# A change to a kernel

A Trainium2 kernel in Tile. Each change is traced through the code before it is run; then its result is given, and at the end why.

## The inputs

From the reference program:

~~~python
D_MODEL = 1024
BATCH = 1
SEQ = 512
DEPTH = 1
GRID_W = 64
CTX_LEN = 256
NORM_EPS = 1e-6
N_MOD = 6
NA_HEADS = 16
NA_HEAD_DIM = 64
NA_WIDTH = NA_HEADS * NA_HEAD_DIM
NA_KH = 8
NA_KW = 16
ROPE_BASE = 10000.0
SSD_WIDTH = 2 * D_MODEL
SSD_HEAD_DIM = 64
SSD_HEADS = SSD_WIDTH // SSD_HEAD_DIM
SSD_GROUPS = 4
SSD_STATE = 128
SSD_CONV = 5
SSD_CHUNK = 128
SSD_XBC = SSD_WIDTH + 2 * SSD_GROUPS * SSD_STATE
N_EXPERTS = 16
EXPERT_FF = 2048
EC_CAPACITY_FACTOR = 2
IN_COLS = 3 * NA_WIDTH + SSD_WIDTH + SSD_XBC + 2 * SSD_HEADS + 2 * D_MODEL
DEPTH_2 = 2
HEAD_DIM = 64
N_HEADS = D_MODEL // HEAD_DIM
N_HEADS_A = N_HEADS // 4
N_HEADS_B = N_HEADS // 4
N_HEADS_C = N_HEADS - N_HEADS_A - N_HEADS_B
WIDTH_A = N_HEADS_A * HEAD_DIM
WIDTH_B = N_HEADS_B * HEAD_DIM
WIDTH_C = N_HEADS_C * HEAD_DIM
DIFF_DIM = HEAD_DIM // 2
ROPE_THETA = 500000.0
ROPE_FRACTION = 4
Q_BLOCK = 128
MOBA_BLOCK = 256
MOBA_TOPK = 3
MOBA_Q_CHUNK = 32
SW_BLOCK = 128
CONV_WIDTH = 3
EPS = 1e-6
def setup_inputs(seed=0):
    out = dict(first_inputs(seed))
    for name, value in second_inputs(seed + 1).items():
        if name != "x":
            out[name + "_2"] = value
    return out
def setup_inputs(seed=0):
    import zlib
    import numpy as np
    out = dict(_drawn_inputs(seed))
    spreads = {}
    factors = {'norm_post_ffn': 7.358,
     'na_rpb': 8.0,
     'ssd_d_skip': 3.347,
     'g_mix_2': 3.477,
     'lambda_k1_2': 4.677,
     'lambda_q2_2': 3.232,
     'lambda_k2_2': 3.15,
     'g_diff_2': 5.768,
     'g_ffn_2': 3.087,
     'conv_b_2': 5.911,
     'g_final_2': 2.839}
    for name, (base, spread) in spreads.items():
        noise = np.random.default_rng([zlib.crc32(name.encode()), seed]).standard_normal(out[name].shape)
        drawn = base * np.exp(spread * noise) if base else spread * noise
        out[name] = jnp.asarray(drawn.astype(out[name].dtype))
    for name, factor in factors.items():
        out[name] = (out[name] * factor).astype(out[name].dtype)
    return out
~~~

## The kernel

This version passes the check below. Parts that the changes do not touch are left out, as marked.

~~~python
import math
from contextlib import ExitStack
import numpy as np
import concourse.bass as bass
import concourse.tile as tile
from concourse import mybir
F32 = mybir.dt.float32
F32R = mybir.dt.float32r
I32 = mybir.dt.int32
AF = mybir.ActivationFunctionType
ALU = mybir.AluOpType
AX = mybir.AxisListType
# ... lines 13 to 49 left out
    for kind, (hd, h) in enumerate(((64, 8), (32, 4))):
# ... lines 51 to 58 left out
    mult = (dist <= 128).astype(int) + (dist % 4 == 0) + (dist % 16 == 0)
# ... lines 60 to 102 left out
class Stream:
    def __init__(self, kb, pool, raw_bufs, pair_bufs, raw_k=4):
        self.kb, self.nc, self.pool, self.raw_k = kb, kb.nc, pool, raw_k
# ... lines 106 to 123 left out
    def add(self, u):
# ... lines 125 to 135 left out
        last = {}
        for i, s in enumerate(u.steps):
            last[s[0]] = i
        u.last = {}
# ... lines 140 to 143 left out
    def pump(self, force=False):
        nc = self.nc
        moved = True
        while moved:
# ... lines 148 to 160 left out
            while (not self.stop and self.pair_i < len(self.pair_q) and self.pair_live < self.pair_max
                   and self.pair_q[self.pair_i][0] < self.raw_i
                   and (force or self.raw_q[self.pair_q[self.pair_i][0]][4] + self.wait <= self.count)):
                ri, k, kn, key, nco, lastk = self.pair_q[self.pair_i]
# ... lines 165 to 169 left out
                src = raw[:, k:k + kn, :nco]
# ... lines 171 to 182 left out
    def low(self):
        if self.rest is None:
            return
        key, eng, src, wh, wl, kn, nco, ri = self.rest
# ... lines 187 to 253 left out
class KB:
    def __init__(self, tc, A, out):
        self.tc, self.nc, self.A, self.out = tc, tc.nc, A, out
        self.ps_es = None
        self.rot = []
    def warm(self, tag, n, after=None):
        ps = self.bank([128, 512], F32, tag, "warm")
# ... lines 261 to 264 left out
    def banks(self, **n):
# ... lines 266 to 269 left out
        self.ps_pool = self.ps_es.enter_context(
            self.tc.tile_pool(name="psum", bufs=1, space=PSUM, reuse_waits="tile"))
    def bank(self, shape, dt, tag, name):
        if tag == "g" and self.rot:
            self.rot.append(self.rot.pop(0))
            tag = self.rot[-1]
        return self.ps_pool.tile(shape, dt, tag=tag, name=name, bufs=self.ps_n[tag])
    def mm3(self, ps, l, lh, r, rh, first, last, skip=False):
        nc = self.nc
        nc.tensor.matmul(ps, l, r, start=first, stop=False, skip_group_check=skip)
        nc.tensor.matmul(ps, l, rh, start=False, stop=False, skip_group_check=skip)
        nc.tensor.matmul(ps, lh, r, start=False, stop=last, skip_group_check=skip)
    def group_b(self, u, c0, acts, n, evac, tag="g", kc=8, k0=0, p0=0):
# ... lines 283 to 293 left out
        ps = {}
# ... lines 295 to 308 left out
    def group_a(self, u, acts, ncols, evac, tag="g", kc=8, p0=0):
# ... lines 310 to 327 left out
        V, w = self.nc.vector, self.nw[h]
# ... lines 329 to 337 left out
    def norm_turn(self, h, tags, between=(), each=None):
        nc = self.nc
        between = list(between)
# ... lines 341 to 390 left out
    def angles(self, pool):
        nc, V = self.nc, self.nc.vector
        self.trig = pool.tile([128, T], F32, name="trig")
        fr = pool.tile([12, 1], F32, name="freq")
        nc.scalar.dma_start(fr, self.A["freq"])
        tl = lambda nm, tag: pool.tile([128, T], F32, tag=tag, bufs=2, name=nm)[:12]
        pi = pool.tile([128, T], I32, tag="tmp", bufs=2, name="posi")[:12]
        nc.scalar.dma_start(pi, bc_rows(self.A["pos"], T, 12))
        a, n, nh, nl = tl("a", "yh"), tl("n", "yh"), tl("nh", "yl"), tl("nl", "yl")
        big = 1.5 * 2.0 ** 23
        V.tensor_copy(a, pi)
        V.tensor_scalar(a, a, fr, None, op0=ALU.mult)
        def rnd(dst, src, scale):
            V.tensor_scalar(dst, src, scale, None, op0=ALU.mult)
            V.tensor_scalar(dst, dst, big, None, op0=ALU.add)
            V.tensor_scalar(dst, dst, -big, None, op0=ALU.add)
        rnd(n, a, 1 / (2 * math.pi))
        rnd(nh, n, 1 / 2048)
        V.scalar_tensor_tensor(nl, nh, -2048.0, n, op0=ALU.mult, op1=ALU.add)
        rest, parts = 2 * math.pi, []
        for bits in (8, 19, 30):
            q = math.floor(rest * 2 ** bits) / 2 ** bits
            parts.append(q)
            rest -= q
        for q in parts + [rest]:
            V.scalar_tensor_tensor(a, nh, -2048.0 * q, a, op0=ALU.mult, op1=ALU.add)
            V.scalar_tensor_tensor(a, nl, -q, a, op0=ALU.mult, op1=ALU.add)
        lim = 3.1415925
        V.tensor_scalar(a, a, lim, -lim, op0=ALU.min, op1=ALU.max)
        V.scalar_tensor_tensor(n, a, -1.0, a, op0=ALU.mult, op1=ALU.min)
        V.tensor_scalar(n, n, math.pi / 2, None, op0=ALU.add)
        nc.scalar.activation(self.trig[32:44], a, AF.Sin)
        nc.scalar.activation(self.trig[:12], n, AF.Sin)
    def rsqrt(self, v, n, pool, bufs=2):
# ... lines 425 to 428 left out
    def rsqrt_ops(self, v, n, pool, bufs=2, tag=None):
        V = self.nc.vector
# ... lines 431 to 476 left out
def first_block(kb, es, after):
    nc, tc, A = kb.nc, kb.tc, kb.A
    V, S, G, P = nc.vector, nc.scalar, nc.gpsimd, nc.tensor
    keep = es.enter_context(tc.tile_pool(name="keep", bufs=1))
    ident = keep.tile([128, 128], F32, name="ident")
    S.dma_start(ident, A["ident"])
    kb.ident = ident
# ... lines 484 to 486 left out
    kb.st = st
    kb.banks(g=2, s=2, t=1, m=2, o=1)
    PS = kb
# ... lines 490 to 530 left out
    for t in (4, 5, 0, 1, 2, 3):
        src = A["x"][128 * t:128 * t + 128] if t < 4 else A["ctx"][128 * (t - 4):128 * (t - 4) + 128]
# ... lines 533 to 565 left out
        ps = PS.bank([128, 512], F32, "gsm"[n % 3], "xTp")
# ... lines 567 to 582 left out
    def modulate(v, src, hi, lo, each):
        def scale(k):
            V.tensor_scalar(src[:, k], src[:, k], gsc[:, v, k:k + 1], shc[:, v, k:k + 1], op0=ALU.mult, op1=ALU.add)
# ... lines 586 to 598 left out
    px = pxx.enter_context(tc.tile_pool(name="px", bufs=1, reuse_waits="tile"))
# ... lines 600 to 605 left out
    def conv(ps, n, ch, acc, first=True, rest=True):
# ... lines 607 to 616 left out
        ps = []
# ... lines 618 to 637 left out
    def dt_ops(t0, nt):
# ... lines 639 to 644 left out
        def turn():
            b["t"] = PS.bank([128, 512], F32, "m", "dtn")[:, :n]
            for t in range(nt):
                P.transpose(b["t"][:, 64 * t:64 * t + 64], dtT[:, 128 * (t0 + t):128 * (t0 + t) + 128], ident[:64, :64])
            tt(th(xr), th(b["t"]), dtb[:, None, :].to_broadcast([128, nt, 64]), op=ALU.add)
# ... lines 650 to 707 left out
    def ctx_states(g):
        xd = {}
        def turn(t):
            ps = PS.bank([128, 512], F32, "tm"[t], "xn")
            for j in range(4):
                P.transpose(ps[:, 128 * j:128 * j + 128], xcs[g][:, j, 128 * t:128 * t + 128], ident)
            for dr in range(2):
                hd = dr * 32 + 8 * g
                xd[dr, t] = pc2.tile([128, 512], F32, tag="xd", bufs=4, name="xd")
                V.tensor_tensor(hv(xd[dr, t]), hv(ps), bch(ddc[:, t, hd:hd + 8]), op=ALU.mult)
# ... lines 718 to 727 left out
    def ada_load2(i):
        ada_t[i] = px.tile([128, 4, 512], F32, tag="aw", bufs=3, name="aw2")
        c0 = 2048 + 2048 * (i // 8)
# ... lines 731 to 772 left out
    kb.rot = ["g", "s"]
# ... lines 774 to 860 left out
    kb.rot = []
# ... lines 862 to 892 left out
    def na_s(i):
# ... lines 894 to 910 left out
        if not b:
# ... lines 912 to 916 left out
            for lo in (False, True):
                for m in range(2):
                    r = slice(64 * m, 64 * m + 64) if lo else slice(0, 128)
                    q, k = e["q"][r, m], e["kl"][r] if lo else e["k"][:, m]
                    P.matmul(u["ps"][m][:, 256:], q[:, T:], k[:, T:], start=False, stop=lo,
                             skip_group_check=True)
# ... lines 923 to 932 left out
            p_ = pv.tile([128, 512], F32, tag="P", bufs=4, name="P")
            view = lambda a: a[:, o:].rearrange("p (a k) -> p a k", a=nb)
            V.tensor_tensor_reduce(out=view(p_), in0=view(u["ps"][s]), in1=mask_ap(n, s, b), scale=-0.125, scalar=3e38,
                                   op0=ALU.add, op1=ALU.min, accum_out=neg)
# ... lines 937 to 961 left out
    def na_pv(i):
# ... lines 963 to 968 left out
        for x in (2, 3, 0, 1):
            for s in range(2):
                c0 = 128 * (n % 2) + 64 * s
# ... lines 972 to 980 left out
                P.matmul(ov, l, pt_[:, 128 * x:128 * x + 128], start=b == 0 and x == 2, stop=x == 1,
                         skip_group_check=True)
# ... lines 983 to 990 left out
    def bc_unit(g):
# ... lines 992 to 1003 left out
        def nat_b():
# ... lines 1005 to 1008 left out
            S.activation(e["bn"], ps, AF.Copy)
# ... lines 1010 to 1012 left out
    def xs_unit(g):
        u = Unit([([(0, A["w_in"][512 * i:512 * i + 512, OXBC + 512 * g:OXBC + 512 * g + 512])], 4) for i in range(2)], 512)
        e = SG[g]
        def ev(j):
            def f(ps):
# ... lines 1018 to 1020 left out
                if j == 3:
                    S.activation(e["xs"], e["xs"], AF.Silu)
# ... lines 1023 to 1026 left out
    def gate_early(n, pool, tag):
        u = Unit([([(0, A["w_in"][512 * i:512 * i + 512, OG + 512 * n:OG + 512 + 512 * n])], 4) for i in range(2)], 512)
        def ev(j):
            def f(ps):
                t_ = pool().tile([128, T], F32, tag=tag, bufs=2, name="gate")
                S.activation(t_, ps, AF.Tanh, scale=0.5)
# ... lines 1033 to 1093 left out
    S.activation(ah, acs[:, 0:4], AF.Copy)
    V.tensor_tensor(al, acs[:, 0:4], ah.bitcast(F32), op=ALU.subtract)
    nv = nat.rearrange("p dg c h -> p c dg h")
    for i, s_ in enumerate((ah.bitcast(F32), al, ah.bitcast(F32), al)):
        V.tensor_copy(nv[:, :, :, 8 * i:8 * i + 8], s_.rearrange("p c (dg h) -> p c dg h", h=8))
    def z_unit(g):
        u = Unit([([(0, A["w_in"][512 * i:512 * i + 512, OZ + 512 * g:OZ + 512 * g + 512])], 4) for i in range(2)], 512)
        e = SG[g]
        def ev(j):
            def f(ps):
                t_ = p2.tile([128, T], F32, tag="th", bufs=2, name="th")
                uu = e["xs"][:, j]
                S.activation(t_, ps, AF.Tanh, scale=0.5)
# ... lines 1107 to 1125 left out
    def ssd_pre(g):
# ... lines 1127 to 1133 left out
        for dr in range(2):
            tp = PS.bank([128, 512], F32, "m", "natT")
            P.transpose(tp[:, :128], nat[:, 4 * dr + g].rearrange("p c h -> p (c h)"), ident)
# ... lines 1137 to 1139 left out
            S.activation(ts, tp[:, :128], AF.Copy)
            V.tensor_scalar(lt, tp[:, :128], sel[:, 16:17], sel[:, 17:18], op0=ALU.mult, op1=ALU.add)
            LR.append((lt, rh))
            def rows(hs, ts=ts, rh=rh):
                for h in hs:
                    S.activation(rh[:, h], ts, AF.Identity, scale=sel[:, h:h + 1], bias=sel[:, 8 + h:9 + h])
            for i in range(4):
                e["rows"].append(lambda i=i, f=rows: f((2 * i, 2 * i + 1)))
        for i in range(8):
            st.defer(RW[0] + RW[1] * i, lambda: e["rows"] and e["rows"].pop(0)())
    def ssd_core(g, fill):
        e = SG[g]
        hd = [dr * 32 + 8 * g for dr in range(2)]
# ... lines 1153 to 1156 left out
        def state_xd(dr, c):
            xd = p2.tile([128, 512], F32, tag="xd", bufs=2, name="xd")
            G.tensor_tensor(hv(xd), hv(xdt[dr][:, c]), bch(dte[:, c, hd[dr]:hd[dr] + 8]), op=ALU.mult)
            pre[dr, c] = xd
        def state_hm(dr, c):
            hm = p2.tile([128, 512], F32, tag="hm", bufs=1, name="hm")
            G.tensor_tensor(hv(hm), hv(hst[dr][c]), bch(cdec[:, c, hd[dr]:hd[dr] + 8]), op=ALU.mult)
            pre["hm"] = hm
        def state(dr, c):
            sp = PS.bank([128, 512], F32, "m", "stp")
            P.matmul(sp, e["bn"][:, 128 * c:128 * c + 128], pre.pop((dr, c)), start=True, stop=True)
            n = c + 1 if dr == 0 else c - 1
            hst[dr][n] = p2.tile([128, 512], F32, tag=f"h{dr}", bufs=2 if dr == 0 else 4, name="h")
            V.tensor_tensor(hst[dr][n], pre.pop("hm"), sp, op=ALU.add)
        state_hm(1, 3)
        for c in (3, 2, 1, 0):
            ps = PS.bank([128, 512], F32, "t", "xn")
            for j in range(4):
                P.transpose(ps[:, 128 * j:128 * j + 128], e["xs"][:, j, 128 * c:128 * c + 128], ident)
            for dr in (1, 0):
                V.tensor_tensor(hv(xdt[dr][:, c]), hv(ps), bch(dtv[:, c, hd[dr]:hd[dr] + 8]), op=ALU.mult)
# ... lines 1178 to 1188 left out
        while e["rows"]:
            e["rows"].pop(0)()
        Y = {}
        def cb(c):
            ps = PS.bank([128, 512], F32, "m", "cb")
            tk = slice(128 * c, 128 * c + 128)
# ... lines 1195 to 1199 left out
        def decay(c, dr):
            for hh in range(2):
# ... lines 1202 to 1205 left out
                S.activation(ps, ps, AF.Relu, scale=-1.0)
                S.activation(m.rearrange("p h l -> p (h l)"), ps, AF.Exp, scale=-1.0)
                V.tensor_tensor(m, m, Y[c]["cb"][:, dr, None, :].to_broadcast([128, 4, 128]), op=ALU.mult)
                Y[c]["m"][dr, hh] = m
        def off(c):
            tt = []
            tk = slice(128 * c, 128 * c + 128)
            for dr in range(2):
# ... lines 1214 to 1216 left out
                V.tensor_tensor(hv(t_), hv(ps), bch(Eac[:, c, hd[dr]:hd[dr] + 8]), op=ALU.mult)
                tt.append(t_)
            G.tensor_tensor(tt[0], tt[0], tt[1], op=ALU.add)
            Y[c]["off"] = tt[0]
        def diag(c, dr):
# ... lines 1222 to 1224 left out
            for h in range(8):
                r0 = 64 * (h % 2)
                P.matmul(y[r0:r0 + 64, 128 * (h // 2):128 * (h // 2) + 128], xdt[dr][:, c, 64 * h:64 * h + 64],
                         Y[c]["m"].get((dr, h // 4))[:, h % 4], start=dr == 0 and h < 2, stop=False, skip_group_check=True)
        def close(c):
            y = Y[c]["y"]
            for j in range(4):
                P.matmul(y[:, 128 * j:128 * j + 128], Y[c]["off"][:, 128 * j:128 * j + 128], ident, start=False, stop=True,
                         skip_group_check=True)
# ... lines 1234 to 1265 left out
    def gate_unit(n, dst, c0):
        u = Unit([([(0, A["w_in"][512 * i:512 * i + 512, c0 + 512 * n:c0 + 512 * n + 512])], 4) for i in range(2)], 512)
# ... lines 1268 to 1300 left out
    kb.banks(g=4, t=2, m=2)
# ... lines 1302 to 1307 left out
    p3b = p3x.enter_context(tc.tile_pool(name="p3b", bufs=1, reuse_waits="tile"))
# ... lines 1309 to 1315 left out
    def load():
        if todo:
            n, k = key = todo.pop(0)
            loads[key] = t_ = p3b.tile([128, T], F32, tag="ld", bufs=4, name="ld")
            (nc.sync if n == "o" and k < 4 else S).dma_start(t_, sp_na[k] if n == "o" else sp_y[k // 4, :, k % 4])
    def split(src, nm, pool):
        hi, lo = (pool.tile([128, T], F32R, tag="act", bufs=16 if pool is not p3b else 22, name=nm + c) for c in "hl")
        S.activation(hi, src, AF.Copy)
        V.tensor_tensor(lo, src, hi.bitcast(F32), op=ALU.subtract)
        return hi, lo
    def o_prep(k):
        if k:
            load()
        oa[k] = split(loads.pop(("o", k)), "o", p3b)
    def y_prep(k):
        load()
        t_ = loads.pop(("y", k))
        V.scalar_tensor_tensor(t_, t_, cols[:, 80 + k:81 + k], RB[:, k // 4], op0=ALU.mult, op1=ALU.mult)
        ya[k] = split(t_, "y", py if k < 8 else p3b)
# ... lines 1335 to 1339 left out
    def col2():
        for p_, j0, dst, b in ((0, 2, sh2, 32), (1, 0, gs2, 40)):
            ps = PS.bank([128, 512], F32, "t", "c2")
            for m in range(4):
                P.transpose(ps[:, 128 * m:128 * m + 128], mod[:, p_, 128 * m:128 * m + 128], ident)
# ... lines 1345 to 1349 left out
        ps = PS.bank([128, 512], F32, "m", "shw")
# ... lines 1351 to 1355 left out
    def branch_unit(w, r0, n, acts, ev):
        u = Unit([([(0, A[w][r0 + 512 * i:r0 + 512 * i + 512, 512 * n:512 * n + 512])], 4) for i in range(2)], 512)
        for j in range(4):
            kb.group_b(u, 128 * j, acts, T, lambda ps, j=j: ev(4 * n + j, ps))
        return st.add(u)
    def out_unit(n):
        u = Unit([([(0, A["w_out"][512 * i:512 * i + 512, 512 * n:512 * n + 512])], 4) for i in range(2)], 512)
        def ev(t):
            def f(ps):
                S.activation(mix[:, t, 512 * n:512 * n + 512], ps, AF.Copy)
# ... lines 1366 to 1373 left out
        V.tensor_tensor(U_[k], U_[k], ps, op=ALU.mult)
    def ev_s(half):
        def f(k, ps):
# ... lines 1377 to 1380 left out
            else:
# ... lines 1382 to 1384 left out
                S.activation(hi, t_, AF.Copy)
# ... lines 1386 to 1406 left out
    py = yx.enter_context(tc.tile_pool(name="py", bufs=1, side="right", reuse_waits="tile"))
# ... lines 1408 to 1423 left out
    px = rx.enter_context(tc.tile_pool(name="px", bufs=1, side="right", reuse_waits="tile"))
# ... lines 1425 to 1458 left out
    def x1_chain(t, us):
        v = pr.tile([128, 3], F32, tag="v3", bufs=2, name="v3")
        n = len(us)
        for i, u in enumerate(us):
            V.tensor_copy(v[:, i:i + 1], late_q.pop(u))
# ... lines 1464 to 1468 left out
        if t is not None:
            for c in range(2 if t == 3 else 1):
                o = slice(512 * c, 512 * c + 512) if t == 3 else slice(0, D)
                V.scalar_tensor_tensor(mix[:, t, o], mix[:, t, o], r[:, n - 1:n], R1[:, o], op0=ALU.mult, op1=ALU.mult)
                (V if t == 3 else G).tensor_tensor(X[:, t, o], X[:, t, o], mix[:, t, o], op=ALU.add)
        return {u: r[:, i:i + 1] for i, u in enumerate(us)}
    def logits(u, r):
        V.scalar_tensor_tensor(aff[:, u], logit[u][:, :16], r, shw, op0=ALU.mult, op1=ALU.add)
    def halves(u, r, pool):
        S.activation(hh[:, u], X[:, u], AF.Copy, scale=r)
        if pool:
            S.activation(mix[:, u], X[:, u], AF.Copy, scale=r)
# ... lines 1481 to 1496 left out
    def router(t):
        hT = [pr.tile([128, 512], F32, tag="hT", bufs=4, name="hT") for _ in range(2)]
        hTs[t] = hT
        for i in range(2):
            ps = PS.bank([128, 512], F32, "t", "hTp")
            for k in range(4):
                P.transpose(ps[:, 128 * k:128 * k + 128], X[:, t, 512 * i + 128 * k:512 * i + 128 * k + 128], ident)
            if i and t != 2:
                V.tensor_copy(hT[i], ps)
            else:
                S.activation(hT[i], ps, AF.Copy)
    def router2(t):
        hT = hTs.pop(t)
# ... lines 1510 to 1513 left out
    r1 = late_q.pop("r1")
# ... lines 1515 to 1520 left out
    V.tensor_reduce(m4, aff, axis=AX.X, op=ALU.max)
    V.tensor_tensor(aff, aff, b16(m4), op=ALU.subtract)
# ... lines 1523 to 1525 left out
    V.tensor_reduce(m4, aff, axis=AX.X, op=ALU.add)
    V.reciprocal(m4, m4)
    V.tensor_tensor(aff, aff, b16(m4), op=ALU.mult)
    wk = pr.tile([128, D], F32, tag="row", bufs=2, name="wk")[:16, :T]
    cum = pr.tile([128, D], F32, tag="row", bufs=2, name="cum")[:16, :T]
    ps = PS.bank([128, 512], F32, "t", "affT")
    for t in range(4):
        P.transpose(ps[:16, 128 * t:128 * t + 128], aff[:, t], ident)
# ... lines 1534 to 1536 left out
        V.max(out=m8, in_=wk)
        V.match_replace(out=wk, in_to_replace=m8, in_values=wk, imm_value=-1.0)
        if i >= WR[0]:
            kb.warm("m", WR[1], m8)
    V.tensor_scalar(wk, wk, 0.0, None, op0=ALU.is_lt)
    V.tensor_tensor_scan(cum, wk, wk, 0.0, op0=ALU.add, op1=ALU.bypass)
    V.tensor_tensor(cum, cum, wk, op=ALU.mult)
    slot = pm.tile([128, 4, 16], F32, name="slot")
    ps = PS.bank([128, 512], F32, "t", "slT")
    for t in range(4):
        P.transpose(ps[:, 16 * t:16 * t + 16], cum[:, 128 * t:128 * t + 128], ident[:16, :16])
    V.tensor_scalar(slot.rearrange("p t e -> p (t e)"), ps[:, :64], -1.0, None, op0=ALU.add)
    rows.close()
    ux.close()
    one.close()
    wx.close()
    kb.px, kb.X, kb.HA, kb.HB = px, X, HA, HB
    kb.gcols = px.tile([128, 32], F32, name="gcols")
    ex.run(X, R3, hh, hl, aff, slot, after)
    def done():
        ex.right.close()
# ... lines 1558 to 1564 stand in the diff
        self.kb, self.gs, self.sh = kb, gs, sh
        self.pools = []
        self.queue = []
        self.next = 0
        self.tiles = {}
        self.free = [i for i in (0, 2, 1, 3, 4) for _ in range(NTILES[i])]
# ... lines 1571 to 1594 stand in the diff
                break
# ... lines 1596 to 1607 stand in the diff
        i = self.home.pop(key)
        self.free.append(i)
        self.pump()
    def run(self, X, R3, hh, hl, aff, slot, after):
        kb, ident = self.kb, self.kb.ident
        nc, tc, A = kb.nc, kb.tc, kb.A
        V, S, G, P = nc.vector, nc.scalar, nc.gpsimd, nc.tensor
        ws = ExitStack()
        self.pools = [ws.enter_context(tc.tile_pool(name=f"xw{i}", bufs=1, reuse_waits="tile")) for i in range(3)]
        kb.banks(ga=2, up=2, t=1, d=2, m=1)
        pe = self.right.enter_context(tc.tile_pool(name="pe", bufs=1, side="right", reuse_waits="tile"))
        iota = pe.tile([128, 64], F32, name="iota")
# ... lines 1620 to 1622 left out
        self.pools += [first.enter_context(tc.tile_pool(name=f"xw{i}", bufs=1, reuse_waits="tile")) for i in (3, 4)]
        self.pump()
        xe, GT, gates, acts, down = {}, {}, {}, {}, {}
        def one_hot(g):
            hot[g] = pe.tile([128, 4, 4, 64], F32R, tag="hot", bufs=1, name="hot")
            for t in range(4):
                V.tensor_tensor(hot[g][:, t], slot[:, t, 4 * g:4 * g + 4, None].to_broadcast([128, 4, 64]),
                                iota[:, None, :].to_broadcast([128, 4, 64]), op=ALU.is_equal)
        def gather(g, q=None, ks=range(4)):
            if g not in xe:
                xe[g] = [(py if g % 2 else pe).tile([128, 4, 256], F32, tag=f"xe{i}", bufs=1, name="xe") for i in range(2)]
            x = xe[g]
            e0, ne = (4 * g, 4) if q is None else (4 * g + 2 * q, 2)
            sl = slice(64 * (e0 - 4 * g), 64 * (e0 - 4 * g) + 64 * ne)
            for k2 in ks:
                ps = kb.bank([128, 512], F32, "m" if k2 % 2 else "t", "gx")
                for kk in range(2):
                    k = 2 * k2 + kk
                    for t in range(4):
                        r = hot[g][:, t, e0 - 4 * g:e0 - 4 * g + ne]
                        o = ps[:, 256 * kk:256 * kk + 64 * ne]
                        P.matmul(o, hh[:, t, 128 * k:128 * k + 128], r, start=t == 0, stop=False, skip_group_check=True)
                        P.matmul(o, hl[:, t, 128 * k:128 * k + 128], r, start=False, stop=t == 3, skip_group_check=True)
                for kk in range(2):
                    k = 2 * k2 + kk
                    a, b = self.gs[:, k:k + 1], self.sh[:, k:k + 1]
                    o = ps[:, 256 * kk:256 * kk + 64 * ne]
                    if k2 % 2:
                        V.tensor_scalar(x[1][:, 2 * (k2 // 2) + kk, sl], o, a, b, op0=ALU.mult, op1=ALU.add)
                    else:
                        S.activation(x[0][:, 2 * (k2 // 2) + kk, sl], o, AF.Identity, scale=a, bias=b)
        def pair_prep(p):
            h2 = hot[p // 2][:, :, 2 * (p % 2):2 * (p % 2) + 2].bitcast(F32)
            ps = kb.bank([128, 512], F32, "t", "GTp")
            for t in range(4):
                P.transpose(ps[:, 128 * t:128 * t + 128], h2[:, t], ident)
            GT[p] = pe.tile([128, 512], F32R, tag="GT", bufs=2, name="GT")
            S.activation(GT[p], ps, AF.Copy)
            ps = kb.bank([128, 512], F32, "m", "gcol")
            for t in range(4):
                P.matmul(ps[:, :16], h2[:, t], aff[:, t], start=t == 0, stop=t == 3)
# ... lines 1664 to 1715 stand in the diff
            S.activation(hi, down[h], AF.Copy, scale=gates[p])
            V.scalar_tensor_tensor(lo, down[h], gates[p], hi.bitcast(F32), op0=ALU.mult, op1=ALU.subtract)
            acts["y", p, h] = hi, lo
        def scatter(p, h, tags=("t", "m")):
            hi, lo = acts.pop(("y", p, h))
            for t in range(4):
                ps = kb.bank([128, 512], F32, tags[t % len(tags)], "sc")
                P.matmul(ps, GT[p][:, 128 * t:128 * t + 128], hi, start=True, stop=False)
                P.matmul(ps, GT[p][:, 128 * t:128 * t + 128], lo, start=False, stop=True)
                o = Y[:, t, 512 * h:512 * h + 512]
                if p == 0:
                    S.activation(o, ps, AF.Copy)
                else:
                    V.tensor_tensor(o, o, ps, op=ALU.add)
                if p == 7:
                    tmp = py.tile([128, 512], F32, tag="tmp", bufs=2, name="tmp")
                    S.activation(tmp, o, AF.Square, accum_out=v8[:, h, t:t + 1])
# ... lines 1733 to 1765 stand in the diff
                v20 = py.tile([128, 6, 4], F32, name="v20")
                v8, w8, v4, w4 = v20[:, 0:2], v20[:, 2:4], v20[:, 4], v20[:, 5]
                gv = py.tile([128, 512], F32, tag="tmp", bufs=2, name="gv")[:32, :128]
                S.dma_start(gv, A["gvec"])
                selr = py.tile([128, T], F32, name="selr").rearrange("p (a b c) -> p a b c", a=2, b=2)
                for i in range(2):
                    S.dma_start(selr[32 * i:32 * i + 12], A["selr"])
                sc = py.tile([128, 400], F32, name="lscr")
                nr, lv = sc[:, 0:2], sc[:, 8:264].rearrange("p (a b c) -> p a b c", a=2, b=4)
                pr = sc[:, 264:392].rearrange("p (a b c) -> p a b c", a=2, b=2)
# ... lines 1776 to 1782 stand in the diff
        after()
        kb.norm_new(0)
        rs = {}
        def r_ops(h):
            t = slice(2 * h, 2 * h + 2)
            y, ops = kb.rsqrt_ops(v4[:, t], 2, py)
            for i in range(2):
                rs[2 * h + i] = y[:, i:i + 1]
            return [lambda: V.tensor_tensor(v4[:, t], v8[:, 0, t], v8[:, 1, t], op=ALU.add),
                    lambda: V.tensor_scalar(v4[:, t], v4[:, t], 1.0 / D, EPS, op0=ALU.mult, op1=ALU.add)] + ops
        def x2(t):
            for c in range(2):
                o = slice(512 * c, 512 * c + 512)
                V.scalar_tensor_tensor(X[:, t, o], Y[:, t, o], rs[t], X[:, t, o], op0=ALU.mult, op1=ALU.add)
                kb.norm_half(t, c, py.tile([128, 512], F32, tag="tmp", bufs=2, name="tmp"))
# ... lines 1798 to 1805 left out
        kb.norm_turn(0, ("ga", "up"))
# ... lines 1807 to 1809 left out
        kb.moe_rest = kb.norm_fin(1)
DFF = 2816
QA, KA, VA, QB, KB_, VB, QC, KC, VC = 0, 256, 512, 768, 1024, 1280, 1536, 2048, 2560
def second_block(kb, es):
    nc, tc, A, ident = kb.nc, kb.tc, kb.A, kb.ident
    V, S, G, P = nc.vector, nc.scalar, nc.gpsimd, nc.tensor
    PS = kb
# ... lines 1817 to 1823 left out
    def unit(parts, r0=0, nk=8):
        raws = []
        for i in range(0, nk, 2):
            n = min(2, nk - i)
            pcs, o = [], 0
            for a, c0, w in parts:
                pcs.append((o, a[r0 + 128 * i:r0 + 128 * (i + n), c0:c0 + w]))
                o += w
            raws.append((pcs, n))
        return Unit(raws, sum(p_[2] for p_ in parts))
    def v_unit(parts, dst, hook=None):
        u = unit(parts)
        for t in range(4):
            def ev(ps, t=t):
                S.activation(dst[t], ps, AF.Copy)
# ... lines 1839 to 1845 left out
    def add_group(u, chunks, acts, t, n, hook=None, p0=0):
# ... lines 1847 to 1851 left out
        kb.group_a(u, lambda k: tuple(v[:, 128 * t:128 * t + 128] for v in acts(chunks[k])), 512, ev, kc=len(chunks), p0=p0)
    def last_unit(w, chunks, acts, hook):
        u = Unit([r for n in range(2) for r in chunk_raws(w, chunks, n)], 512)
        for t in range(4):
            for n in range(2):
                add_group(u, chunks, acts, t, n, hook, len(u.raws) // 2 * n)
        return st.add(u)
    def add_unit(w, chunks, n, acts, hook=None):
        u = Unit(chunk_raws(w, chunks, n), 512)
        for t in range(4):
            add_group(u, chunks, acts, t, n, hook)
# ... lines 1863 to 1871 left out
    for kind in range(2):
        for i in range(2):
            trig.append(PS.bank([128, 512], F32, "dtdm"[2 * kind + i], "trg"))
            P.matmul(trig[-1], kb.tmp[0][32 * i:32 * i + 12, kind, i], kb.trig[32 * i:32 * i + 12], start=True, stop=True)
    yield
    for kind in range(2):
        S.activation(rope[:, kind, 0], trig[2 * kind], AF.Identity, bias=kb.tmp[2][:, kind:kind + 1])
        S.activation(rope[:, kind, 1], trig[2 * kind + 1], AF.Copy)
# ... lines 1880 to 1885 left out
    kb.banks(g=2, s=3, m=2, o=1)
# ... lines 1887 to 1897 left out
        V.tensor_reduce(sm, pr, axis=AX.X, op=ALU.add)
# ... lines 1899 to 1914 left out
    def conv_turn(vt):
        ps = PS.bank([128, 512], F32, "m", "ccT")
        for a in range(2):
            P.transpose(ps[:, 88 * a:88 * a + 88], vt[:, a], ident[:88, :88])
        V.tensor_copy(cc.rearrange("p a c -> p (a c)"), ps[:, :176])
    def attention(L, vab, uv):
        kb.rot = []
# ... lines 1922 to 1935 left out
        def halves(kind):
            if kind != "a":
                return [(m, slice(64 * m, 64 * m + 64), slice(64 - 64 * m, 128 - 64 * m)) for m in range(2)]
            return [(m, slice(64 * s + 32 * m, 64 * s + 32 * m + 32), slice(64 * s + 32 - 32 * m, 64 * s + 64 - 32 * m))
                    for s in range(2) for m in range(2)]
        def qk_unit(p, q0, k0):
# ... lines 1942 to 1952 left out
            def ev_k(n):
                def f(ps):
# ... lines 1955 to 1959 left out
                    def split():
                        for m in range(2):
                            S.activation(k[:, m], v, AF.Copy)
                        eng.tensor_tensor(kl, v, k[:, 0].bitcast(F32), op=ALU.subtract)
                    def twice():
                        for m, r, o in halves(kind):
                            S.activation(k[o, m], v[r], AF.Copy)
# ... lines 1967 to 1969 left out
            def ev_q(n):
                def f(ps):
# ... lines 1972 to 1975 left out
                    def split():
                        if kind == "a":
                            for m in range(2):
                                S.activation(q[:, m], v, AF.Copy)
                        for m, r, o in halves(kind):
                            if kind != "a":
                                S.activation(q[r, m], v[r], AF.Copy)
# ... lines 1983 to 2007 left out
        seq = [(n, i, s) for n, (kind, _) in enumerate(pairs) for i in range(4) for s in ((0, 1) if kind == "a" else (None,))]
        Hs, O = {}, {}
        def step_s(x):
# ... lines 2011 to 2013 left out
            t = slice(128 * i, 128 * i + 128)
            b = slice(64 * s, 64 * s + 64) if kind == "a" else slice(0, 128)
            for m in range(2):
                ps = PS.bank([128, 512], F32, "s", "S")[:, :nk]
                P.matmul(ps, e["q"][b, m, t], e["k"][b, m, :nk], start=True, stop=False)
                h["ps"].append(ps)
            for m in range(2):
                r = slice(64 * s + 32 * m, 64 * s + 32 * m + 32) if kind == "a" else slice(64 * m, 64 * m + 64)
# ... lines 2022 to 2024 left out
        def step_soft(x):
# ... lines 2026 to 2029 left out
            scale = (32 if kind == "a" else 64) ** -0.5
            h["p"] = []
            h["sm"] = sm = pa.tile([128, 2], F32, tag="sm", bufs=3, name="sm")
            for m in range(2):
                neg = pa.tile([128, 1], F32, tag="neg", bufs=4, name="neg")
                p_ = pa.tile([128, T], F32, tag="P", bufs=4, name="P")[:, :nk]
                V.tensor_tensor_reduce(out=p_, in0=h["ps"][m], in1=strip, scale=-scale, scalar=3e38, op0=ALU.add,
                                       op1=ALU.min, accum_out=neg)
                S.activation(p_, p_, AF.Exp, bias=neg, scale=-1.0, accum_out=sm[:, m:m + 1])
                h["p"].append(p_)
            del h["ps"]
        def step_norm(x):
            n, i, s = seq[x]
            h = Hs[x]
            sm = h.pop("sm")
            r = pa.tile([128, 2], F32, tag="r", bufs=2, name="r")
            V.reciprocal(r, sm)
            if s is None:
                for m, p_ in enumerate(h["p"]):
# ... lines 2049 to 2055 left out
        def step_t(x):
# ... lines 2057 to 2059 left out
            for m, p_ in enumerate(h["p"]):
                ps = PS.bank([128, 512], F32, "m", "PTp")
                for k in range(i + 1):
                    P.transpose(ps[:, 128 * k:128 * k + 128], p_[:, 128 * k:128 * k + 128], ident)
                pt = pa.tile([128, T], F32, tag="PT", bufs=2, name="PT")
                if (m if s is None else s) == 0:
                    S.activation(pt[:, :nk], ps[:, :nk], AF.Copy)
                else:
                    V.tensor_copy(pt[:, :nk], ps[:, :nk])
                h["pt"].append(pt)
            del h["p"]
        def step_pv(x):
            n, i, s = seq[x]
            kind, ch = pairs[n]
            h = Hs.pop(x)
            if i == 0 and not s:
                O[n] = PS.bank([128, 512], F32, "o", "O")
            vt, c0 = (vc, 128 * (ch - 4)) if kind == "c" else (vab, 128 * ch)
            for k in range(i + 1):
                for m, pt in enumerate(h["pt"]):
                    hd = m if s is None else s
                    P.matmul(O[n][64 * hd:64 * hd + 64, 128 * i:128 * i + 128], vt[k][:, c0 + 64 * hd:c0 + 64 * hd + 64],
                             pt[:, 128 * k:128 * k + 128], start=i == 0 and k == 0, stop=k == i, skip_group_check=True)
            if i == 3 and s != 0:
                return n
        def split(n, o):
            hi, lo = o_chunk(pairs[n][1])
            S.activation(hi, o, AF.Copy)
            V.tensor_tensor(lo, o, hi.bitcast(F32), op=ALU.subtract)
        def close(n):
            o = O.pop(n)
# ... lines 2091 to 2095 left out
            S.activation(ot, o, AF.Copy)
# ... lines 2097 to 2114 left out
            def turn():
                ps = PS.bank([128, 512], F32, "m", "yb")
                for t in range(4):
                    P.transpose(ps[:, 128 * t:128 * t + 128], h["rb"][:, 128 * t:128 * t + 128], ident)
                V.scalar_tensor_tensor(ot, ot, gd[:, L:L + 1], ps, op0=ALU.mult, op1=ALU.mult)
                split(n, ot)
            return [var, spread, turn]
# ... lines 2122 to 2125 left out
        for x in range(NS + 3):
# ... lines 2127 to 2138 left out
            if 3 <= x:
# ... lines 2140 to 2149 left out
                elif late:
                    late.pop(0)()
# ... lines 2152 to 2165 left out
    def mlp(L):
        pf = gf = None
        WU, WD = A["w_up_2"][L], A["w_down_2"][L]
        hid = {}
        def final(h):
# ... lines 2171 to 2173 left out
            for t in ((0, 1), (3, 2))[h]:
# ... lines 2175 to 2177 left out
                for i in range(n):
                    c = slice(i * D // n, (i + 1) * D // n)
                    if t == 2:
                        S.activation(o, X[:, t], AF.Copy, scale=rt)
# ... lines 2182 to 2195 left out
        def junk():
            return pf.tile([128, T], F32, tag="ga", bufs=4, name="junk")
        def conv(ps, ch, acc):
            S.activation(acc, ps, AF.Identity, scale=cc[:, 2, ch:ch + 1], bias=cc[:, 3, ch:ch + 1])
# ... lines 2200 to 2202 left out
        def up_unit(n):
            u = unit([(WU, 256 * n, 256), (WU, DFF + 256 * n, 256)])
            g = {}
            def ev_g(j):
                def f(ps):
                    g[j] = pf.tile([128, T], F32, tag="ga", bufs=4, name="ga")
                    conv(ps, 2 * n + j, g[j])
                    st.defer(HS, lambda: S.activation(g[j], g[j], AF.Silu))
                return f
            def ev_v(j):
                def f(ps):
# ... lines 2214 to 2216 left out
                    def split():
                        hi = pf.tile([128, T], F32R, tag="hid", bufs=30, name="hidh")
                        lo = pf.tile([128, T], F32R, tag="hid", bufs=30, name="hidl")
                        S.activation(hi, v, AF.Copy)
                        V.tensor_tensor(lo, v, hi.bitcast(F32), op=ALU.subtract)
                        hid[2 * n + j] = hi, lo
# ... lines 2223 to 2227 left out
            else:
                for c0, ev in groups:
                    kb.group_b(u, c0, kb.act_h, T, ev)
# ... lines 2231 to 2233 left out
        def h_chunk(k):
            return hid[k]
# ... lines 2236 to 2272 left out
def kernel(**inputs):
# ... lines 2274 to 2283 left out
    with tile.TileContext(nc) as tc, ExitStack() as es:
        es.enter_context(tc.manual_schedule())
        kb = KB(tc, aps, out)
        second = second_block(kb, es)
        first_block(kb, es, lambda: next(second))
# ... lines 2289 to 2293 left out
~~~

## The check

Each version is built for the chip and then run in the instruction-level simulator with its race detector on. The run must end, and the outputs must be finite and agree with the reference within bounds. A version can fail by a data race, a semaphore race, a deadlock, NaN or inf, wrong values, a read of memory that it has not written, or a refusal by the build. The simulator fills memory that was never written with NaN and refuses most reads of bytes that still belong to an earlier tile. Tile gives a tile its slot at its first write; tiles of one tag take their slots in the order in which the code first writes them, while other ready work may be reordered; a deadlock over slots is found when the kernel is built.

## Change 1, to the kernel above

~~~diff
--- before.py
+++ after.py
@@ -1558,7 +1558,6 @@
         mx.close()
     kb.moe_done = done
     es.callback(lambda: rx.close())
-LASTX = 3
 NTILES = (2, 5, 2, 4, 3)
 class Experts:
     def __init__(self, kb, gs, sh):
@@ -1571,24 +1570,28 @@
         self.home = {}
         self.right = ExitStack()
         A = kb.A
-        for s in range(33):
-            p, f = divmod(s, 4)
+        def wide(p, w):
+            for k in range(8):
+                for e in range(2):
+                    self.queue.append(((p, w, k, e), A[w][2 * p + e, 128 * k:128 * k + 128]))
+        def deep(p, js):
+            for j in js:
+                for e in range(2):
+                    self.queue.append(((p, "w_down", j, e), A["w_down"][2 * p + e, 256 * j:256 * j + 256].rearrange(
+                        "(p r) d -> p (r d)", r=2)))
+        for p in range(9):
             if p < 8:
-                for w in ("w_gate", "w_up"):
-                    for h in range(2):
-                        for e in range(2):
-                            self.queue.append(((p, f, w, h, e), A[w][2 * p + e, 512 * h:512 * h + 512,
-                                                                     512 * f:512 * f + 512]))
-            if s:
-                p, f = divmod(s - 1, 4)
-                for h in range(2):
-                    for e in range(2):
-                        self.queue.append(((p, f, "w_down", h, e), A["w_down"][
-                            2 * p + e, 512 * f:512 * f + 512, 512 * h:512 * h + 512]))
+                wide(p, "w_gate")
+            if p:
+                deep(p - 1, range(4))
+            if p < 8:
+                wide(p, "w_up")
+            if p:
+                deep(p - 1, range(4, 8))
     def pump(self):
         while self.next < len(self.queue):
             key, src = self.queue[self.next]
-            if 4 * key[0] + key[1] + (key[2] == "w_down") > LASTX:
+            if self.next >= 32:
                 self.free = [i for i in self.free if i < 3]
             m = 2 if self.next == len(self.queue) - 2 else 1
             if len(self.free) < m:
@@ -1596,12 +1599,15 @@
             new = []
             for key, src in self.queue[self.next:self.next + m]:
                 i = self.home[key] = self.free.pop(0)
-                t = self.tiles[key] = self.pools[i].tile([128, 4, 512], F32, tag="xw", bufs=NTILES[i], name="xw")
-                new.append((t, src.rearrange("(k p) f -> p k f", p=128)))
-            for j in range(m):
-                k = slice(4 * j // m, 4 * (j + 1) // m)
+                t = self.tiles[key] = self.pools[i].tile([128, 2048], F32, tag="xw", bufs=NTILES[i], name="xw")
+                new.append((t, src))
+            for h in range(m):
                 for t, src in new:
-                    self.kb.nc.sync.dma_start(t[:, k], src[:, k])
+                    if m == 1:
+                        self.kb.nc.sync.dma_start(t, src)
+                    else:
+                        t, src = (v.rearrange("p (r d) -> p r d", r=2)[:, :, 512 * h:512 * h + 512] for v in (t, src))
+                        self.kb.nc.sync.dma_start(t, src)
             self.next += m
     def drop(self, key):
         del self.tiles[key]
@@ -1664,52 +1670,60 @@
             gates[p] = pe.tile([128, 1], F32, tag="gcol", bufs=2, name="gcol")
             for e in range(2):
                 V.tensor_copy(gates[p][64 * e:64 * e + 64], ps[64 * e:64 * e + 64, 2 * p + e:2 * p + e + 1])
-        def hidden(p, f, between=None):
-            ps = {}
-            for w, tag in (("w_gate", "ga"), ("w_up", "up")):
-                ps[w] = kb.bank([128, 512], F32, tag, tag)
-                for h in range(2):
-                    for k in range(4):
-                        for e in range(2):
-                            c0 = 64 * (2 * (p % 2) + e)
-                            c = 4 * h + k
-                            P.matmul(ps[w][64 * e:64 * e + 64], xe[p // 2][c // 2 % 2][:, 2 * (c // 4) + c % 2, c0:c0 + 64],
-                                     self.tiles[p, f, w, h, e][:, k], start=h == 0 and k == 0, stop=h == 1 and k == 3,
-                                     skip_group_check=True)
+        def hidden(p, w, between=None):
+            ps = [kb.bank([128, 512], F32, "ga" if c < 2 else "up", "hd") for c in range(4)]
+            for k in range(8):
+                for c in range(4):
                     for e in range(2):
-                        self.drop((p, f, w, h, e))
-                    if between:
-                        between = between()
-            a = pe.tile([128, 512], F32, tag="hid", bufs=2, name="hid")
-            S.activation(a, ps["w_gate"], AF.Silu)
-            V.tensor_tensor(a, a, ps["w_up"], op=ALU.mult)
-            acts[p, f] = a
-        def turn(p, f):
-            a = acts.pop((p, f))
-            tp = kb.bank([128, 512], F32, "t", "hidT")
-            for k in range(4):
-                P.transpose(tp[:, 128 * k:128 * k + 128], a[:, 128 * k:128 * k + 128], ident)
-            b = pe.tile([128, 512], F32, tag="hidT", bufs=2, name="hidT")
-            V.tensor_copy(b, tp)
-            return b
-        def back(p, f):
-            b = turn(p, f)
-            for h in range(2):
-                if f == 0:
-                    down[h] = kb.bank([128, 512], F32, "d", "down")
-                for k in range(4):
-                    if k == 2 and h and (p, f) == (7, 3):
-                        scatter(p, 0, ("ga", "up", "t", "m"))
-                    for e in range(2):
-                        P.matmul(down[h][64 * e:64 * e + 64], b[:, 128 * k + 64 * e:128 * k + 64 * e + 64],
-                                 self.tiles[p, f, "w_down", h, e][:, k], start=f == 0 and k == 0, stop=f == 3 and k == 3,
+                        c0 = 64 * (2 * (p % 2) + e)
+                        P.matmul(ps[c][64 * e:64 * e + 64], xe[p // 2][k // 2 % 2][:, 2 * (k // 4) + k % 2, c0:c0 + 64],
+                                 self.tiles[p, w, k, e][:, 512 * c:512 * c + 512], start=k == 0, stop=k == 7,
                                  skip_group_check=True)
                 for e in range(2):
-                    self.drop((p, f, "w_down", h, e))
-                if p == 7 and f == 3:
-                    scale(p, h)
-                    if h:
-                        scatter(p, h, ("ga", "up", "t", "m"))
+                    self.drop((p, w, k, e))
+                if between and k == 3:
+                    between()
+            for c in range(4):
+                if w == "w_gate":
+                    acts[p, c] = pe.tile([128, 512], F32, tag="hid", bufs=4, name="hid")
+                    S.activation(acts[p, c], ps[c], AF.Silu)
+                else:
+                    V.tensor_tensor(acts[p, c], acts[p, c], ps[c], op=ALU.mult)
+        def turn(p):
+            b = []
+            for c in range(4):
+                a = acts.pop((p, c)).rearrange("q (j f r) -> q j r f", j=2, r=2)
+                tp = kb.bank([128, 512], F32, "tm"[c % 2], "hidT")
+                for k in range(4):
+                    P.transpose(tp[:, 128 * k:128 * k + 128], a[:, k // 2, k % 2], ident)
+                b.append(py.tile([128, 512], F32, tag="hidT", bufs=4, name="hidT"))
+                if c % 2:
+                    S.activation(b[c], tp, AF.Copy)
+                else:
+                    V.tensor_copy(b[c], tp)
+            acts[p] = b
+        def back(p, js):
+            if js[0] == 0:
+                for h in range(2):
+                    down[h] = kb.bank([128, 512], F32, "d", "down")
+            for j in js:
+                last = p == 7 and j == 7
+                order = [(r, h) for r in range(2) for h in range(2)] if not last else [(r, h) for h in range(2) for r in range(2)]
+                for n, (r, h) in enumerate(order):
+                    b = acts[p][j // 2][:, 256 * (j % 2) + 128 * r:256 * (j % 2) + 128 * r + 128]
+                    for e in range(2):
+                        w = self.tiles[p, "w_down", j, e]
+                        P.matmul(down[h][64 * e:64 * e + 64], b[:, 64 * e:64 * e + 64],
+                                 w[:, 1024 * r + 512 * h:1024 * r + 512 * h + 512], start=j == 0 and r == 0,
+                                 stop=j == 7 and r == 1, skip_group_check=True)
+                    if last and n % 2:
+                        scale(p, h)
+                    if last and n == 2:
+                        scatter(p, 0, ("ga", "up", "t", "m"))
+                if last:
+                    scatter(p, 1, ("ga", "up", "t", "m"))
+                for e in range(2):
+                    self.drop((p, "w_down", j, e))
         def scale(p, h):
             hi = py.tile([128, 512], F32R, tag="yh", bufs=2, name="yh")
             lo = py.tile([128, 512], F32R, tag="yl", bufs=2, name="yl")
@@ -1733,33 +1747,23 @@
                     G.tensor_tensor(o, o, R3[:, 512 * h:512 * h + 512], op=ALU.mult)
         one_hot(0)
         gather(0, 0, (0, 1))
-        for s in range(33):
-            p, f = divmod(s, 4)
+        for p in range(9):
             if p < 8:
-                hidden(p, f, (lambda: gather(0, 0, (2, 3))) if s == 0 else None)
-            if s == 0:
-                pair_prep(0)
-            if s == LASTX + 2:
-                ps = kb.bank([128, 512], F32, "m", "gvT")
-                P.transpose(ps[:, :32], gv, ident[:32, :32])
-                V.tensor_copy(kb.gcols, ps[:, :32])
-            if s == 2:
+                hidden(p, "w_gate", (lambda: gather(0, 0, (2, 3))) if p == 0 else None)
+            if p == 0:
                 gather(0, 1)
-            if f == 1 and p % 2 and p < 7:
-                one_hot((p + 1) // 2)
-            if f == 3 and p < 7:
-                pair_prep(p + 1)
-                if p % 2:
-                    gather((p + 1) // 2)
-            if f == 2 and 0 < p:
+            if p > 1:
                 for h in range(2):
-                    scatter(p - 1, h)
-            if 1 <= s < 33:
-                back(*divmod(s - 1, 4))
-                if f == 0 and p < 8:
-                    for h in range(2):
-                        scale(p - 1, h)
-            if s == LASTX:
+                    scatter(p - 2, h)
+            if p < 8:
+                pair_prep(p)
+                if p % 2 and p < 7:
+                    one_hot((p + 1) // 2)
+            if p:
+                back(p - 1, range(4))
+            if p < 8:
+                hidden(p, "w_up")
+            if p == 0:
                 first.close()
                 py = self.right.enter_context(tc.tile_pool(name="py", bufs=1, side="right", reuse_waits="tile"))
                 Y = py.tile([128, 4, D], F32, name="Y")
@@ -1776,7 +1780,19 @@
                 S.dma_start(nr, A["norope"])
                 S.dma_start(sc[:, 8:264], bc_rows(A["lamv"], 256))
                 kb.tmp = selr, sc, nr, lv, pr, sc[:, 392:396].rearrange("p (a b) -> p a b", a=2)
-            if s == LASTX + 3:
+            if p:
+                back(p - 1, range(4, 8))
+                if p < 8:
+                    for h in range(2):
+                        scale(p - 1, h)
+            if p < 8:
+                turn(p)
+            if p % 2 and p < 7:
+                gather((p + 1) // 2)
+            if p == 1:
+                ps = kb.bank([128, 512], F32, "m", "gvT")
+                P.transpose(ps[:, :32], gv, ident[:32, :32])
+                V.tensor_copy(kb.gcols, ps[:, :32])
                 kb.angles(py)
         ws.close()
         after()
~~~

### Trace

1. The diff in order.
 - `LASTX` goes. The weight queue is now `wide` (128 rows by 2048) and `deep` (256 rows, two per partition).
 - `pump` stops using pools 3 and 4 at `self.next >= 32`. The `xw` tile becomes `[128, 2048]`, the same 8 KiB. The last two entries load in column halves.
 - `hidden(p, w)` uses four banks, two `ga` and two `up`. `hid` has bufs 4.
 - `turn(p)` transposes strided columns through `t` and `m` into `hidT`, now in `py` with bufs 4.
 - `back(p, js)` accumulates in `down[h]`, tag `d`.
 - The main loop has 9 trips. `scatter(p - 2)`, `pair_prep`, `one_hot`, `gather`, `scale`, the `gvT` bank and `kb.angles(py)` take new places.

2. Queue and slots. `free` starts as 0,0,2,2,1x5,3x4,4x3, which is 16 slots. The first 16 entries are `w_gate` of pair 0 and the next 16 are its `w_up`. From entry 32 on only pools 0 to 2 remain, 9 slots. All tiles of pools 3 and 4 are dropped by `hidden(0, "w_up")`, which stands before `first.close()`. Queue order for trip p is gate p, down p-1 rows 0-3, up p, down p-1 rows 4-7. The loop consumes in that order, and drops are oldest first in each pool. The length is 256 + 128 = 384, so the `m = 2` case is at 382 and waits for two free slots. This closes.

3. Do the indices of the first product match? The weight chunk k holds rows 128k and on. `xe[p // 2][k // 2 % 2][:, 2 * (k // 4) + k % 2` is chunk k, because `gather` stores k = 2*k2+kk at `x[k2 % 2]`, `2 * (k2 // 2) + kk`. For pair 0, chunks 0-3 come from `gather(0, 0, (0, 1))`, and chunks 4-7 from the `between` call at k == 3, before k = 4 reads them. Columns for q = 1 are written by `gather(0, 1)` in trip 0 and read in trip 1. Correct.

4. Do the indices of the second product match? `a` is viewed `"q (j f r) -> q j r f"`, so block k = 2j+r holds hidden unit 512c + 256j + 2f + r on row f. `deep` puts row 256j + 2p + r at column 1024r. `back` takes `acts[p][j // 2][:, 256 * (j % 2) + 128 * r`. These agree. In the last j the order is (0,0),(1,0),(0,1),(1,1). `scale` at n = 1 follows the final h = 0 matmul and at n = 3 the final h = 1 one. The loads of the halves cover `512 * h` for both r. Correct.

5. PSUM. `hidden` opens four groups in four banks. Both `e` halves start separately on partitions 0-63 and 64-127, which are different quadrants, and the Trainium skill's PSUM page says groups in different quadrants of one bank are independent. `down[0]` and `down[1]` are separate banks. `scale(p-1)` in trip p reads them before trip p+1 takes new ones. Closes.

6. Space. In `pe`, `hid` grows by 4 KiB and `hidT` leaves with 4 KiB. `py` gains 8 KiB. The printed `py` tiles: Y 16, xe 8, tmp 4, yh 4, yl 4, selr 2, trig 2, lscr about 1.6 KiB, then 8 more, about 50 KiB and small tiles. `first` frees 7 * 8 = 56 KiB of `xw` alone. Omitted lines keep an exact sum from being formed, but the growth fits what is visible.

7. Slots of the other tags. `hot` bufs 1: `one_hot(1)` stands in trip 1 after `pair_prep(1)` and `gather(0, 1)`. `GT` bufs 2: `scatter(p - 2)` precedes `pair_prep(p)`. `gcol` bufs 2: `scale(p-2)` was in trip p-1. `hidT` bufs 4: `turn(p)` follows `back(p - 1, range(4, 8))`. `hid` bufs 4: popped by `turn(p-1)`. All close.

8. Tags `yh` and `yl`, bufs 2. Writers are `scale(p, h)` and also `kb.angles(py)`: `a, n, nh, nl = tl("a", "yh"), tl("n", "yh"), tl("nh", "yl"), tl("nl", "yl")`. In trip 1 the order is `back(0, range(4, 8))`, then `scale(0, 0)` and `scale(0, 1)`, which fill both `yh` and both `yl` slots, then `turn(1)`, `gather(1)`, `gvT`, `kb.angles(py)`. The readers of the scale tiles are in `scatter(0, h)`, which trip 2 issues, after `hidden(2, "w_gate")`. Does `angles` need slots still held? `V.tensor_copy(a, pi)` is the first write of `a`, the third tile of `yh`. It needs the slot of `hi` of (0, 0), released after all four pairs of matmuls in `scatter(0, 0)`.
 The removed code had `angles` at s = 6, after `scatter(p - 1, h)` with f == 2 of that same step and before `scale(1)` at s = 8. There the slots were already released in program order.

9. Can `scatter(0, 0)` finish while `angles` waits? It uses banks `t` and `m`, one each, for four t. For t = 2 the bank `t` must first be emptied by `S.activation(o, ps, AF.Copy)`, as p == 0. On the Scalar queue that copy is written after the two `AF.Sin` activations of `angles`, which read `a` and `n`. Those wait for Vector work, which waits for the slot of `hi`, which waits for t = 3 of the scatter. With queues in code order this is a cycle: PE waits for Scalar, Scalar for Vector, Vector for PE. Even on Vector alone, `n` waits for the second slot, released by `scatter(0, 1)`.

10. Could reordering break the cycle? The scatter does not depend on `angles`, so a scheduler free to place it first would resolve it. The kernel enters `tc.manual_schedule()`, whose name points to code order, and slots are settled at the first write in that order. Its exact behaviour is not printed. Nothing in the printed lines releases `yh` before `angles`.

11. Forecast. Indices, banks, weight slots and the remaining tags hold. The one fault is the place of `kb.angles(py)` between `scale(0, h)` and `scatter(0, h)`, which asks for two `yh` and two `yl` slots while all are held by tiles read only later. Under code order the build should find a deadlock over slots. The residual chance is that the builder moves the scatter ahead.

Verdict before the run: it deadlocks (chance of passing: 22 in 100).

### Result

The version deadlocked.

~~~text
DeadlockException: Deadlock detected!
Tile a_10569 (needed by I-10573, InstTensorCopy from kernel.py::401) is waiting for a slot of tag 'yh' of pool 'py' (bufs=2); all of that tag's slots are held by yh_10447, yh_10451.
Tile sc_10711 (needed by I-10712, InstMatmult from kernel.py::1737) is waiting for a slot of tag 't' of pool 'psum' (bufs=1); all of that tag's slots are held by sc_10703.
Tile xw_10760 (needed by I-10761, InstDMACopy from kernel.py::1607) is waiting for a slot of tag 'xw' (without tag= or offset=, a tile's tag is its name) of pool 'xw0' (bufs=2); all of that tag's slots are held by xw_10645, xw_10693.
If the tiles on a line above must be live at the same time, raise bufs= for their tag or give some of them another tag.
  line 2300, in kernel: with tile.TileContext(nc) as tc, ExitStack() as es:
~~~

## Trying a fix

Steps 8 and 9 found this: `a_10569` is the `angles` tile, `yh_10447` and `yh_10451` are the `hi` tiles of `scale(0, h)`, and `sc_10711` waits for `sc_10703` in `scatter(0, h)`; `xw_10760` waits behind them. With these tags and `bufs`, `angles` must precede those scales or follow that scatter.

~~~diff
--- before.py
+++ after.py
@@ -1781,4 +1781,6 @@
                 S.dma_start(sc[:, 8:264], bc_rows(A["lamv"], 256))
                 kb.tmp = selr, sc, nr, lv, pr, sc[:, 392:396].rearrange("p (a b) -> p a b", a=2)
+            if p == 1:
+                kb.angles(py)
             if p:
                 back(p - 1, range(4, 8))
@@ -1794,5 +1796,4 @@
                 P.transpose(ps[:, :32], gv, ident[:32, :32])
                 V.tensor_copy(kb.gcols, ps[:, :32])
-                kb.angles(py)
         ws.close()
         after()
~~~

In trip 1, before `scale(0, 0)`, both `yh` and both `yl` slots are unused, and `angles` frees them with its own Vector and Scalar work. The `tmp` tag holds only `gv`, so `pi` has the second slot. `py` is already open, and no tile or byte is added. What remains is a wrong value that the deadlock hid; the visible counts close, so passing is likely. Chance of passing: 84 in 100.

The patched version passed the check.

The run confirms that moving `kb.angles(py)` ahead of `scale(0, h)` cures the deadlock, and that no second fault stops the simulated version; the patched version was not run on a chip. The patch gives up only the change's new place for the call: the first `yh` and `yl` tiles of the scales now wait for `angles`. Trip 2, between `scatter(0, h)` and `scale(1, 0)`, would also do by the printed lines, but was not run. The order is not the only cure: as the message says of tags, enough more slots for `yh` and `yl`, or other tags for the tiles of `angles`, would break the cycle too, if the space allows; neither was run.

## Why change 1 failed

Once all of a tag's slots are held, one of them must be freed by work that does not wait for the next tile of that tag. The rule comes from the build's message and from the order of the code. Before the change, `angles` ran at s = 6, after `scatter(0, h)` in that step and before `scale(1, h)` at s = 8, so the scale tiles' last readers already stood ahead of it.

On a chip. The build stops while the instructions are being ordered, so no program exists and nothing reaches a chip.

The trace in hindsight. Steps 8 and 9 hold and decided the case. Step 10 rested on the name `tc.manual_schedule()`, whose behaviour is not printed; the result shows that here the scatter was not moved ahead of `angles`. The pass of the patched version supports the index, bank and weight-slot checks of steps 2 to 5, and shows that the space which step 6 could not sum is enough.

To carry over. When a change moves the producer of a tile to one loop trip and its reader to the next, list every other user of that tag, helpers such as `angles` included, that is written between them, and check whether the reader's release waits behind that user on any engine.
